# FFN input norm: per-token sum of squares and reciprocal root computed directly at full width, with the ones constant moved into the float32r constant tile

A Trainium2 kernel in Tile, reviewed for correctness before it was run.

## The reference

~~~python
import math
import jax
import jax.numpy as jnp
from jax import lax
import numpy as np
D_MODEL = 1024
BATCH = 1
SEQ = 512
DEPTH = 2
D_MIX = D_MODEL
HG_HEADS = 4
HG_DK = 64
HG_DV = 64
HG_QK = HG_HEADS * HG_DK
HG_W = HG_HEADS * HG_DV
GD_HEADS = 4
GD_DK = 128
GD_DV = 128
GD_QK = GD_HEADS * GD_DK
GD_W = GD_HEADS * GD_DV
RG_W = D_MIX - HG_W - GD_W
RG_BLOCKS = 4
RG_BD = RG_W // RG_BLOCKS
RG_C = 8.0
CONV_W = 4
D_FF = 2816
CHUNK = 64
EPS = 1e-6
SPLIT_SIZES = (HG_QK, HG_QK, HG_W, HG_W, GD_QK, GD_QK, GD_W, GD_W, GD_HEADS, GD_HEADS, RG_W, RG_W)
SPLIT_POINTS = tuple(int(p) for p in np.cumsum(SPLIT_SIZES)[:-1])
N_IN = int(sum(SPLIT_SIZES))
kernel_name = 'hybrid_hgrn2_gdn_rglru_macaron'
def rmsnorm(x, w):
    xf = x.astype(jnp.float32)
    y = xf * lax.rsqrt(jnp.mean(xf * xf, axis=-1, keepdims=True) + EPS)
    return (y * w.astype(jnp.float32)).astype(x.dtype)
def head_rmsnorm(o, w):
    return o * lax.rsqrt(jnp.mean(o * o, axis=-1, keepdims=True) + EPS) * w.astype(jnp.float32)
def l2norm(t):
    return t * lax.rsqrt(jnp.sum(t * t, axis=-1, keepdims=True) + EPS)
def causal_depthwise_conv(x, w):
    return lax.conv_general_dilated(
        x, w[:, None, :].astype(x.dtype), window_strides=(1,), padding=[(CONV_W - 1, 0)],
        dimension_numbers=('NWC', 'WIO', 'NWC'), feature_group_count=x.shape[-1])
def to_chunks(t):
    b, l, h, d = t.shape
    return t.reshape(b, l // CHUNK, CHUNK, h, d).transpose(1, 0, 3, 2, 4)
def from_chunks(t):
    n, b, h, c, d = t.shape
    return t.transpose(1, 0, 3, 2, 4).reshape(b, n * c, h, d)
def swiglu(h, w_gate, w_up, w_down):
    return (jax.nn.silu(h @ w_gate) * (h @ w_up)) @ w_down
def hgrn2_chunked(q, k, v, logf):
    qc, kc, vc, gc = to_chunks(q), to_chunks(k), to_chunks(v), to_chunks(logf)
    _, b, h, _, dk = qc.shape
    dv = vc.shape[-1]
    causal = jnp.tril(jnp.ones((CHUNK, CHUNK), dtype=bool))[:, :, None]
    def step(state, inp):
        qi, ki, vi, gi = inp
        cum = jnp.cumsum(gi, axis=2)
        diff = cum[:, :, :, None, :] - cum[:, :, None, :, :]
        decay = jnp.exp(jnp.where(causal, diff, -jnp.inf))
        scores = jnp.einsum('bhtd,bhsd,bhtsd->bhts', qi, ki, decay)
        o = (jnp.einsum('bhts,bhsv->bhtv', scores, vi)
             + jnp.einsum('bhtd,bhdv->bhtv', qi * jnp.exp(cum), state))
        last = cum[:, :, -1:, :]
        state = (state * jnp.exp(last[:, :, 0, :, None])
                 + jnp.einsum('bhsd,bhsv->bhdv', ki * jnp.exp(last - cum), vi))
        return state, o
    s0 = jnp.zeros((b, h, dk, dv), jnp.float32)
    _, o = lax.scan(step, s0, (qc, kc, vc, gc))
    return from_chunks(o)
def gated_delta_chunked(q, k, v, g, beta):
    qc, kc, vc = to_chunks(q), to_chunks(k), to_chunks(v)
    gc = to_chunks(g[..., None])[..., 0]
    bc = to_chunks(beta[..., None])[..., 0]
    _, b, h, _, dk = qc.shape
    dv = vc.shape[-1]
    incl = jnp.tril(jnp.ones((CHUNK, CHUNK), dtype=bool))
    strict = jnp.tril(jnp.ones((CHUNK, CHUNK), dtype=bool), k=-1)
    eye = jnp.eye(CHUNK, dtype=jnp.float32)
    def step(state, inp):
        qi, ki, vi, gi, bi = inp
        cum = jnp.cumsum(gi, axis=-1)
        decay = jnp.exp(jnp.where(incl, cum[..., :, None] - cum[..., None, :], -jnp.inf))
        kb = ki * bi[..., None]
        lower = jnp.where(strict, jnp.einsum('bhtd,bhsd->bhts', kb, ki) * decay, 0.0)
        rhs = jnp.concatenate([vi * bi[..., None], kb * jnp.exp(cum)[..., None]], axis=-1)
        sol = lax.linalg.triangular_solve(eye + lower, rhs, left_side=True, lower=True,
                                          unit_diagonal=True)
        u, w = sol[..., :dv], sol[..., dv:]
        v_new = u - jnp.einsum('bhtd,bhdv->bhtv', w, state)
        scores = jnp.einsum('bhtd,bhsd->bhts', qi, ki) * decay
        o = (jnp.einsum('bhtd,bhdv->bhtv', qi * jnp.exp(cum)[..., None], state)
             + jnp.einsum('bhts,bhsv->bhtv', scores, v_new))
        last = cum[..., -1:]
        state = (state * jnp.exp(last)[..., None]
                 + jnp.einsum('bhsd,bhsv->bhdv', ki * jnp.exp(last - cum)[..., None], v_new))
        return state, o
    s0 = jnp.zeros((b, h, dk, dv), jnp.float32)
    _, o = lax.scan(step, s0, (qc, kc, vc, gc, bc))
    return from_chunks(o)
def rg_lru(xc, wr, br, wi, bi, lam):
    b, l, _ = xc.shape
    xb = xc.reshape(b, l, RG_BLOCKS, RG_BD)
    r = jax.nn.sigmoid(jnp.einsum('blni,nio->blno', xb, wr.astype(jnp.float32)).reshape(b, l, RG_W)
                       + br.astype(jnp.float32))
    ig = jax.nn.sigmoid(jnp.einsum('blni,nio->blno', xb, wi.astype(jnp.float32)).reshape(b, l, RG_W)
                        + bi.astype(jnp.float32))
    log_a = -RG_C * r * jax.nn.softplus(-lam.astype(jnp.float32))
    a = jnp.exp(log_a)
    bx = jnp.sqrt(-jnp.expm1(2.0 * log_a)) * (ig * xc)
    def combine(c1, c2):
        a1, b1 = c1
        a2, b2 = c2
        return a1 * a2, a2 * b1 + b2
    _, hs = lax.associative_scan(combine, (a, bx), axis=1)
    return hs
def hybrid_mixer(h, lb, w_in, hg_norm_w, gd_conv_w, gd_a_log, gd_dt_bias, gd_norm_w,
                 rg_conv_w, rg_conv_b, rg_wr, rg_br, rg_wi, rg_bi, rg_lambda, w_out):
    b, l, _ = h.shape
    f32 = jnp.float32
    proj = (h @ w_in).astype(f32)
    (hg_q, hg_f, hg_i, hg_g, gd_q, gd_k, gd_v, gd_z, gd_b, gd_a,
     rg_x, rg_gate) = jnp.split(proj, SPLIT_POINTS, axis=-1)
    lbf = lb.reshape(HG_HEADS, HG_DK)
    q = jax.nn.silu(hg_q).reshape(b, l, HG_HEADS, HG_DK) * (HG_DK ** -0.5)
    f = lbf + (1.0 - lbf) * jax.nn.sigmoid(hg_f.reshape(b, l, HG_HEADS, HG_DK))
    o_hg = hgrn2_chunked(q, 1.0 - f, hg_i.reshape(b, l, HG_HEADS, HG_DV), jnp.log(f))
    o_hg = head_rmsnorm(o_hg, hg_norm_w) * jax.nn.silu(hg_g.reshape(b, l, HG_HEADS, HG_DV))
    qkv = jax.nn.silu(causal_depthwise_conv(jnp.concatenate([gd_q, gd_k, gd_v], axis=-1), gd_conv_w))
    cq, ck, cv = jnp.split(qkv, (GD_QK, 2 * GD_QK), axis=-1)
    cq = l2norm(cq.reshape(b, l, GD_HEADS, GD_DK)) * (GD_DK ** -0.5)
    ck = l2norm(ck.reshape(b, l, GD_HEADS, GD_DK))
    beta = jax.nn.sigmoid(gd_b)
    g = -jnp.exp(gd_a_log.astype(f32)) * jax.nn.softplus(gd_a + gd_dt_bias.astype(f32))
    o_gd = gated_delta_chunked(cq, ck, cv.reshape(b, l, GD_HEADS, GD_DV), g, beta)
    o_gd = head_rmsnorm(o_gd, gd_norm_w) * jax.nn.silu(gd_z.reshape(b, l, GD_HEADS, GD_DV))
    xc = causal_depthwise_conv(rg_x, rg_conv_w) + rg_conv_b.astype(f32)
    o_rg = rg_lru(xc, rg_wr, rg_br, rg_wi, rg_bi, rg_lambda) * jax.nn.gelu(rg_gate, approximate=True)
    y = jnp.concatenate([o_hg.reshape(b, l, HG_W), o_gd.reshape(b, l, GD_W), o_rg], axis=-1)
    return y.astype(h.dtype) @ w_out
def setup_inputs(seed: int = 0) -> dict:
    key = jax.random.key(seed)
    ks = jax.random.split(key, 32)
    f32 = jnp.float32
    def nrm(k, shape, scale):
        return jax.random.normal(k, shape, f32) * scale
    def gain(k, shape):
        return 1.0 + 0.02 * jax.random.normal(k, shape, f32)
    dt = jnp.exp(jax.random.uniform(ks[12], (DEPTH, GD_HEADS), f32, math.log(1e-3), math.log(1e-1)))
    a0 = jax.random.uniform(ks[19], (DEPTH, RG_W), f32, 0.9, 0.999) ** (1.0 / RG_C)
    return {
        'x': nrm(ks[0], (BATCH, SEQ, D_MODEL), 1.0),
        'norm_ffn1': gain(ks[1], (DEPTH, D_MODEL)),
        'ffn1_gate': nrm(ks[2], (DEPTH, D_MODEL, D_FF), D_MODEL ** -0.5),
        'ffn1_up': nrm(ks[3], (DEPTH, D_MODEL, D_FF), D_MODEL ** -0.5),
        'ffn1_down': nrm(ks[4], (DEPTH, D_FF, D_MODEL), D_FF ** -0.5),
        'norm_mix': gain(ks[5], (DEPTH, D_MODEL)),
        'w_in': nrm(ks[6], (DEPTH, D_MODEL, N_IN), D_MODEL ** -0.5),
        'hg_lb': nrm(ks[7], (DEPTH, HG_QK), 1.0),
        'hg_norm_w': gain(ks[8], (DEPTH, HG_DV)),
        'gd_conv_w': nrm(ks[9], (DEPTH, CONV_W, 2 * GD_QK + GD_W), CONV_W ** -0.5),
        'gd_a_log': jnp.log(jax.random.uniform(ks[10], (DEPTH, GD_HEADS), f32, 1.0, 16.0)),
        'gd_dt_bias': dt + jnp.log(-jnp.expm1(-dt)),
        'gd_norm_w': gain(ks[11], (DEPTH, GD_DV)),
        'rg_conv_w': nrm(ks[13], (DEPTH, CONV_W, RG_W), CONV_W ** -0.5),
        'rg_conv_b': nrm(ks[14], (DEPTH, RG_W), 0.02),
        'rg_wr': nrm(ks[15], (DEPTH, RG_BLOCKS, RG_BD, RG_BD), RG_BD ** -0.5),
        'rg_br': nrm(ks[16], (DEPTH, RG_W), 0.1),
        'rg_wi': nrm(ks[17], (DEPTH, RG_BLOCKS, RG_BD, RG_BD), RG_BD ** -0.5),
        'rg_bi': nrm(ks[18], (DEPTH, RG_W), 0.1),
        'rg_lambda': jnp.log(a0) - jnp.log1p(-a0),
        'w_out': nrm(ks[20], (DEPTH, D_MIX, D_MODEL), D_MIX ** -0.5),
        'norm_ffn2': gain(ks[21], (DEPTH, D_MODEL)),
        'ffn2_gate': nrm(ks[22], (DEPTH, D_MODEL, D_FF), D_MODEL ** -0.5),
        'ffn2_up': nrm(ks[23], (DEPTH, D_MODEL, D_FF), D_MODEL ** -0.5),
        'ffn2_down': nrm(ks[24], (DEPTH, D_FF, D_MODEL), D_FF ** -0.5),
        'norm_final': gain(ks[25], (D_MODEL,)),
    }
def reference(x, norm_ffn1, ffn1_gate, ffn1_up, ffn1_down, norm_mix, w_in, hg_lb, hg_norm_w,
              gd_conv_w, gd_a_log, gd_dt_bias, gd_norm_w, rg_conv_w, rg_conv_b, rg_wr, rg_br,
              rg_wi, rg_bi, rg_lambda, w_out, norm_ffn2, ffn2_gate, ffn2_up, ffn2_down, norm_final):
    lb_all = jnp.cumsum(jax.nn.softmax(hg_lb.astype(jnp.float32), axis=0), axis=0)
    lb_all = lb_all - lb_all[0]
    for layer in range(DEPTH):
        x = x + 0.5 * swiglu(rmsnorm(x, norm_ffn1[layer]), ffn1_gate[layer], ffn1_up[layer],
                             ffn1_down[layer])
        x = x + hybrid_mixer(rmsnorm(x, norm_mix[layer]), lb_all[layer], w_in[layer], hg_norm_w[layer],
                             gd_conv_w[layer], gd_a_log[layer], gd_dt_bias[layer], gd_norm_w[layer],
                             rg_conv_w[layer], rg_conv_b[layer], rg_wr[layer], rg_br[layer],
                             rg_wi[layer], rg_bi[layer], rg_lambda[layer], w_out[layer])
        x = x + 0.5 * swiglu(rmsnorm(x, norm_ffn2[layer]), ffn2_gate[layer], ffn2_up[layer],
                             ffn2_down[layer])
    return rmsnorm(x, norm_final)
_drawn_inputs = setup_inputs
def setup_inputs(seed=0):
    import zlib
    import numpy as np
    out = dict(_drawn_inputs(seed))
    spreads = {}
    factors = {'norm_ffn1': 3.942,
     'hg_norm_w': 29.483,
     'gd_norm_w': 21.944,
     'rg_br': 200.0,
     'rg_bi': 200.0,
     'norm_ffn2': 5.355,
     'norm_final': 22.068,
     'rg_conv_b': 53.352,
     'rg_lambda': 24.608,
     'rg_conv_w': 8.0,
     'rg_wr': 8.0,
     'rg_wi': 8.0}
    for name, (base, spread) in spreads.items():
        noise = np.random.default_rng([zlib.crc32(name.encode()), seed]).standard_normal(out[name].shape)
        drawn = base * np.exp(spread * noise) if base else spread * noise
        out[name] = jnp.asarray(drawn.astype(out[name].dtype))
    for name, factor in factors.items():
        out[name] = (out[name] * factor).astype(out[name].dtype)
    return out
~~~

## The kernel before

This version passed the check below.

Parts that the change does not touch are left out, as marked.

~~~python
import numpy as np
import concourse.bass as bass
from concourse import mybir
F32 = mybir.dt.float32
F32R = mybir.dt.float32r
I32 = mybir.dt.int32
AF = mybir.ActivationFunctionType
ALU = mybir.AluOpType
AX = mybir.AxisListType
PSUM = bass.MemoryType.PSUM
P = 128
L = 2
D = 1024
S = 512
KT = D // P
FF = 2816
FT = FF // P
NJ = S // P
THIRDS = ((0, 8), (8, 8), (16, 6))
N_GUD = [n for _, n in THIRDS]
EPS = 1e-6
NV = 264
LEVELS = (1, 2, 4, 8, 16, 32, 64)
MASKED = LEVELS[:5]
C_N1, C_NM, C_N2 = 0, 8, 16
C_CW = 24
C_RCW = C_CW + 48
C_RCB = C_RCW + 8
C_BR = C_RCB + 2
C_BI = C_BR + 2
C_LAM = C_BI + 2
C_LB = C_LAM + 2
C_HGW = C_LB + 2
C_GDW = C_HGW + 1
C_AL = C_GDW + 1
C_DT = C_AL + 4
NPC = C_DT + 4
NPAR = L * NPC + 8
K_ID = 0
K_GT = 128
K_ONE = 256
K_LE = 384
K_I16 = 512
K_I32 = 768
K_HALF = K_I32 + 128
K_LV = K_HALF + 2
NCST = K_LV + 64 * len(MASKED)
def bc(ap, n):
    return ap[:, :, None].to_broadcast([ap.shape[0], ap.shape[1], n])
class Slots:
    def __init__(self):
# ... lines 52 to 54 left out
    def due(self, w):
        event, n = w
        return event in self.at and self.now >= self.at[event] + n
    def add(self, line):
        self.sides.append([(None, 0), line])
# ... lines 60 to 73 left out
    def run(self, main):
        main = list(main)
        idle = 0
        while main or self.sides:
            for i, (need, line) in enumerate(main):
                if need is None or self.due(need):
                    del main[i]
                    for _ in line:
# ... lines 82 to 88 left out
class Trunk:
# ... lines 90 to 93 left out
    def nm(self, s):
        self.n += 1
        return f"{s}_{self.n}"
    def tile(self, pool, shape, dt, tag, bufs=None):
        kw = {} if bufs is None else {"bufs": bufs}
        return pool.tile(list(shape), dt, tag=tag, name=self.nm(tag), **kw)
    def bank(self, tag="mm", shape=(P, S)):
        if tag == "hx":
            return self.pair()[:, 0, 0:shape[1]]
        return self.tile(self.pp, shape, F32, tag, 3)
    def pair(self):
        return self.tile(self.pp, (P, 2, S), F32, "hx", 1)
    def tmp(self, shape=(P, S), tag="tmp", dt=F32):
        return self.tile(self.tp, shape, dt, tag)
    def small(self, n, tag="sm", dt=F32):
        return self.tile(self.sp, (P, n), dt, tag)
    def plan_weights(self):
        t, u = self.t, []
        for l in range(L):
            for f in range(2):
                if f == 1:
# ... lines 115 to 118 left out
                    for m in range(KT):
                        u.append((t["wout"][l, m], KT * P))
                for h, (m0, n) in enumerate(THIRDS):
                    for kind, m in ffn_order(h):
                        if kind == "gu":
# ... lines 124 to 133 left out
    def _load(self):
        src, n = self.units[len(self.loaded)]
        raw = self.tile(self.wp, (P, NWU), F32, "wraw", 3)
        self.nc.sync.dma_start(out=raw[:, 0:n], in_=src)
        self.loaded.append((raw, n))
    def begin(self):
        nc, x = self.nc, self.t["x"]
        z = self.tile(self.np_, (P, S), F32, "sq")
        nc.vector.memset(z[:, 0:S // 2], 0.0)
        ps = self.bank("mx")
        for _ in range(6):
            nc.tensor.matmul(ps[:, 0:S // 2], lhsT=z[:, 0:P], rhs=z[:, 0:S // 2], start=True, stop=True)
        half = KT * P // 2
        raws = [self.tile(self.wp, (P, NWU), F32, "wraw", 3) for _ in range(2)]
        def load(i, h, e=nc.sync):
            c = slice(h * half, (h + 1) * half)
            e.dma_start(out=raws[i][:, c], in_=self.units[i][0][:, c])
        def take(k, n=1):
            nc.sync.dma_start(out=self.x[:, k:k + n, :], in_=x[:, k:k + n, :])
        nc.scalar.dma_start(out=self.par, in_=self.t["par"])
        load(0, 0, nc.scalar)
# ... lines 155 to 173 left out
    def _split(self, j=None):
        i = len(self.ready) if j is None else j
        raw, n = self.loaded[i // 2]
        o = n // 2 * (i % 2)
        if i >= 2 * (len(self.units) - LAST):
            hi, lo = [self.tile(self.fp, (P, n // 2), F32R, f"{t}{i}") for t in ("khi", "klo")]
        else:
            hi = self.tile(self.wp, (P, NWU // 2), F32R, "whi")
            lo = self.tile(self.wp, (P, NWU // 2), F32R, "wlo")
        hi, lo, raw = hi[:, 0:n // 2], lo[:, 0:n // 2], raw[:, o:o + n // 2]
        self.nc.scalar.copy(hi, raw)
        self.nc.vector.tensor_tensor(lo, raw, hi.bitcast(F32), ALU.subtract)
        if j is None:
            self.ready.append((hi, lo))
        else:
            self.ready[j] = (hi, lo)
    def weights(self):
        i = self.used
# ... lines 192 to 195 left out
        self.used += 1
        return self.ready[2 * i:2 * i + 2]
    AHEAD_L = 2
    AHEAD_S = 2
    def behind(self, ins, last):
        if last is not None:
            info = mybir.DependencyInfo(mybir.DependencyClass.NoSync, mybir.DependencyReason.DATA)
            self.tc.add_manual_dep(ins.ins, last.ins.name, info, reason="one group at a time in a bank")
    def mm3(self, ps, w, x, order):
        for n, k in enumerate(order):
            self.mm3_step(ps, w, x, n, len(order), k)
    def mm3_step(self, ps, w, x, n, size, k):
        nc = self.nc
        half = size // 2
        i = n - half * (n // half)
        a, b = [t[:, i * P:(i + 1) * P] for t in w[n // half]]
        xh, xl = x[k]
        nc.tensor.matmul(ps, lhsT=a, rhs=xh, start=(n == 0), stop=False)
        nc.tensor.matmul(ps, lhsT=a, rhs=xl, start=False, stop=False)
        nc.tensor.matmul(ps, lhsT=b, rhs=xh, start=False, stop=(n == size - 1))
    def spare(self, i):
        return self.tile(self.ap_, (P, 4, S), F32, f"y{i}")
    def second(self, parts=(0, 1, 2, 3)):
        for i in parts:
            y = self.tile(self.ap_, (P, 4, S), F32R, f"y{i}")
            if i in (0, 3):
                for j in range(2):
                    self.Y[(0 if i == 0 else 6) + j] = (y[:, j, :], y[:, 2 + j, :])
            else:
                for j in range(4):
                    o = self.Y[2 + j] or (None, None)
                    self.Y[2 + j] = (y[:, j, :], o[1]) if i == 1 else (o[0], y[:, j, :])
    def parts(self, k, v):
        yh, yl = self.Y[k]
        self.nc.scalar.copy(yh, v)
        self.nc.vector.tensor_tensor(yl, v, yh.bitcast(F32), ALU.subtract)
    def rsqrt(self, y, v, n, scale, eps, out_scale=None):
        nc = self.nc
        u = self.small(n, "rs_u")
        nc.vector.tensor_scalar(u, v, 0.5 * scale, 0.5 * eps, ALU.mult, ALU.add)
        r = self.small(n, "rs_r")
        nc.vector.tensor_scalar(r.bitcast(I32), u.bitcast(I32), -0.5, float(0x5F3759DF - (1 << 22)),
                                ALU.mult, ALU.add)
        for i in range(2):
            h = self.small(n, "rs_s")
            nc.vector.tensor_tensor(h, r, r, ALU.mult)
            nc.vector.tensor_tensor(h, h, u, ALU.mult)
            r2 = y if i and out_scale is None else self.small(n, "rs_r")
            if i == 0:
                p = self.small(n, "rs_p")
                nc.vector.tensor_scalar(p, h, -1.5, 2.5, ALU.mult, ALU.add)
                nc.vector.tensor_tensor(h, h, p, ALU.mult)
            nc.vector.scalar_tensor_tensor(r2, h, (-1.875, -1.5)[i], r, ALU.add, ALU.mult)
            r = r2
        if out_scale is not None:
            nc.vector.tensor_scalar(y, r, out_scale, None, ALU.mult)
    def norm_begin(self):
        self.ssq = self.tile(self.np_, (P, S), F32, "ssq")
    def norm_add(self, k, c=slice(0, S)):
        nc = self.nc
        if k == 0:
            nc.scalar.activation(self.ssq, self.x[:, 0, :], AF.Square)
        else:
            sq = self.tile(self.np_, (P, S), F32, "sq")[:, c]
            nc.scalar.activation(sq, self.x[:, k, c], AF.Square)
            nc.vector.tensor_tensor(self.ssq[:, c], self.ssq[:, c], sq, ALU.add)
    def scaled(self, k, col):
        nc = self.nc
        w = self.par[:, col + k:col + k + 1]
        xh, xl = self.xh[:, k, :], self.xl[:, k, :]
        nc.scalar.activation(xh, self.x[:, k, :], AF.Copy, scale=w)
        nc.vector.scalar_tensor_tensor(xl, self.x[:, k, :], w, xh.bitcast(F32), ALU.mult, ALU.subtract)
    def norm_end(self, j0=0, n=NJ):
        rt = self.rstd(j0, n)
        return (rt,) + self.spread(rt, n)
    def rstd(self, j0, n, tag="hx"):
        nc = self.nc
        ps = self.bank(tag, (P, n))
        for j in range(n):
            nc.tensor.matmul(ps[:, j:j + 1], lhsT=self.ssq[:, (j0 + j) * P:(j0 + j + 1) * P],
                             rhs=self.one[:, 0:1], start=True, stop=True)
        rt = self.tile(self.np_, (P, NJ), F32, "rt", 2)[:, 0:n]
        self.rsqrt(rt, ps, n, 1.0 / D, EPS)
        return rt
    def spread(self, rt, n, tag="hx"):
        nc = self.nc
        hl = [self.small(n, f"sd_{t}", F32R) for t in "hl"]
        nc.vector.tensor_copy(hl[0], rt)
        nc.vector.tensor_tensor(hl[1], rt, hl[0].bitcast(F32), ALU.subtract)
        pb = self.bank(tag, (P, n * P))
        for j in range(n):
            for i in range(2):
                nc.tensor.matmul(pb[:, j * P:(j + 1) * P], lhsT=hl[i][:, j:j + 1].to_broadcast([P, P]),
                                 rhs=self.ident_r, start=(i == 0), stop=(i == 1))
        rb = self.tile(self.np_, (P, S), F32, "rb")[:, 0:n * P]
        nc.scalar.copy(rb, pb)
        return pb, rb
    def ffn(self, l, f, nxt):
        nc = self.nc
        rt, _, rb = self.norm_end()
        X = [(self.xh[:, k, :], self.xl[:, k, :]) for k in range(KT)]
        self.norm_begin()
        self.second()
        for h in range(3):
            if (l, f, h) == (0, 0, 1):
                self.rg_rates()
                self.lower_bounds()
                self.neg_rates()
            for kind, m in ffn_order(h):
                if kind == "gu":
                    pg, pu = self.bank(), self.bank("mx")
                    wg = self.weights()
                    both = l == 0 and f == 0 and m == 0
                    if both:
                        wu = self.weights()
                        for k in range(KT):
                            self.mm3_step(pg, wg, X, k, KT, k)
                            self.mm3_step(pu, wu, X, k, KT, k)
                    else:
                        self.mm3(pg, wg, X, range(KT))
                    g = self.tmp(tag="fg")
                    nc.vector.tensor_tensor(g, pg, rb, ALU.mult)
                    s = self.tmp(tag="fs")
                    nc.scalar.activation(s, g, AF.Silu)
                    if not both:
                        self.mm3(pu, self.weights(), X, range(KT))
                    u = self.tmp(tag="fu")
                    nc.vector.tensor_tensor(u, pu, rb, ALU.mult)
                    nc.vector.tensor_tensor(u, u, s, ALU.mult)
                    i = [m - m0 for m0, n in THIRDS if m0 <= m < m0 + n][0]
                    if h and m == THIRDS[h][0]:
                        late = (i, u)
                    else:
                        self.parts(i, u)
                elif nxt is None and m[0] == 2 and m[1] >= KT - LAST:
                    ws = (ws if m[1] > KT - LAST else []) + [self.weights()]
                    if m[1] == KT - 1:
                        self.last_down(ws)
                else:
                    third, mt = m
                    n = THIRDS[third][1]
                    pd = self.bank(("mm", "mx")[mt % 2])
                    self.mm3(pd, self.weights(), self.Y, range(n))
                    xm = self.x[:, mt, :]
                    nc.vector.scalar_tensor_tensor(xm, pd, 0.5, xm, ALU.mult, ALU.add)
                    if mt == KT - 1 and third < 2:
                        self.parts(*late)
                    if third == 2:
                        self.norm_add(mt)
                        if nxt is not None:
                            self.scaled(mt, nxt)
    def last_down(self, ws):
        nc = self.nc
        n = THIRDS[2][1]
        H = S // 2
        k0 = KT - LAST
        xw = self.tile(self.fp, (P, KT, S), F32, "xw")
        w = self.par[:, L * NPC:]
        out = self.t["out"]
        for k in range(k0):
            nc.scalar.activation(xw[:, k, :], self.x[:, k, :], AF.Copy, scale=w[:, k:k + 1])
        cs = (slice(0, H), slice(H, S))
        pr = self.pair()
        tok = [[pr[:, 0, :], pr[:, 1, :]], [self.bank("mx") for _ in range(2)]]
        def down(h, i):
            k, c = k0 + i, cs[h]
            pd = self.bank("mm", (P, H))
            for m in range(n):
                self.mm3_step(pd, ws[i], [(a[:, c], b[:, c]) for a, b in self.Y[0:n]], m, n, m)
# ... lines 365 to 368 left out
            self.norm_add(k, c)
            nc.scalar.activation(xw[:, k, c], xm, AF.Copy, scale=w[:, k:k + 1])
            yield
        def by_tokens(k):
            for j in range(2):
                nc.tensor.transpose(tok[j][k // 4][:, (k % 4) * P:(k % 4 + 1) * P],
                                    xw[:, k, H + j * P:H + (j + 1) * P], self.ident)
        with self.tc.manual_schedule(engines={mybir.EngineType.PE}):
            for i in range(LAST):
                for _ in down(0, i):
                    pass
            for i in range(LAST):
                line = down(1, i)
                next(line)
                if i == 2:
                    pb, _ = self.spread(rt, NJ // 2, "mx")
                    for a in range(0, KT, 2):
                        o = xw[:, a:a + 2, cs[0]]
                        nc.vector.tensor_tensor(o, o, pb[:, None, :].to_broadcast([P, 2, H]), ALU.mult)
                        (nc.sync, nc.scalar)[a // 2 % 2].dma_start(
                            out=out[:, 0, a * H:(a + 2) * H].rearrange("p (a t) -> p a t", a=2), in_=o)
                elif i == 3:
# ... lines 391 to 393 left out
                if i == 0:
                    rt = self.rstd(0, NJ // 2, "mm")
                elif i == 1:
                    for k in range(k0):
                        by_tokens(k)
            by_tokens(KT - 2)
            by_tokens(KT - 1)
            rt = self.rstd(NJ // 2, NJ // 2, "mm")
        for i in range(4):
            j, a = i % 2, i // 2
            o = self.tile(self.fp, (P, S), F32, f"ot{i}")
            if j:
                nc.vector.tensor_scalar(o, tok[j][a], rt[:, j:j + 1], None, ALU.mult)
            else:
                nc.scalar.activation(o, tok[j][a], AF.Copy, scale=rt[:, j:j + 1])
            (nc.scalar, nc.sync)[j].dma_start(out=out[:, 1, (2 * j + a) * S:(2 * j + a + 1) * S], in_=o)
    def log1pexp(self, y, v, n):
        nc = self.nc
        a = self.small(n, "sp_a")
        nc.vector.tensor_scalar(a, v, -1.0, None, ALU.mult)
        nc.vector.tensor_tensor(a, a, v, ALU.min)
        z = self.small(n, "sp_z")
        nc.scalar.activation(z, a, AF.Exp)
        q = self.small(n, "sp_q")
        nc.vector.tensor_scalar(q, z, 2.0, None, ALU.add)
        nc.vector.reciprocal(q, q)
        nc.vector.tensor_tensor(q, z, q, ALU.mult)
        w = self.small(n, "sp_w")
        nc.vector.tensor_tensor(w, q, q, ALU.mult)
        r = self.small(n, "sp_r")
        nc.vector.tensor_scalar(r, w, 2.0 / 17, 2.0 / 15, ALU.mult, ALU.add)
        for k in (13, 11, 9, 7, 5, 3, 1):
            nc.vector.tensor_tensor(r, r, w, ALU.mult)
            nc.vector.tensor_scalar(r, r, 2.0 / k, None, ALU.add)
        nc.vector.tensor_tensor(r, r, q, ALU.mult)
        m = self.small(n, "sp_m")
        nc.vector.tensor_scalar(m, v, 0.0, None, ALU.max)
        nc.vector.tensor_tensor(y, r, m, ALU.add)
    def lower_bounds(self):
        nc = self.nc
        a = [self.par[:, l * NPC + C_LB:l * NPC + C_LB + 2] for l in range(L)]
        mx = self.small(2, "lb_m")
        nc.vector.tensor_tensor(mx, a[0], a[1], ALU.max)
        e = []
        for l in range(L):
            d = self.small(2, f"lb_e{l}")
            nc.vector.tensor_tensor(d, a[l], mx, ALU.subtract)
            nc.scalar.activation(d, d, AF.Exp)
            e.append(d)
        s = self.small(2, "lb_s")
        nc.vector.tensor_tensor(s, e[0], e[1], ALU.add)
        nc.vector.reciprocal(s, s)
        for l in range(L):
            nc.vector.tensor_tensor(e[l], e[l], s, ALU.mult)
        self.lb = self.tile(self.cp, (P, 2 * L), F32, "lb")
        self.olb = self.tile(self.cp, (P, 2 * L), F32, "olb")
        c = self.small(2, "lb_c")
        nc.vector.tensor_tensor(c, e[0], e[1], ALU.add)
        nc.vector.tensor_tensor(self.lb[:, 0:2], e[0], e[0], ALU.subtract)
        nc.vector.tensor_tensor(self.lb[:, 2:4], c, e[0], ALU.subtract)
        nc.vector.tensor_scalar(self.olb, self.lb, -1.0, 1.0, ALU.mult, ALU.add)
    def rg_rates(self):
        nc = self.nc
        v = self.small(2 * L, "rr_v")
        for l in range(L):
            c = l * NPC + C_LAM
            nc.vector.tensor_scalar(v[:, 2 * l:2 * l + 2], self.par[:, c:c + 2], -1.0, None, ALU.mult)
        y = self.small(2 * L, "rr_y")
        self.log1pexp(y, v, 2 * L)
        self.rate = self.tile(self.cp, (P, 2 * L), F32, "rate")
        nc.vector.tensor_scalar(self.rate, y, -8.0, None, ALU.mult)
    def neg_rates(self):
        nc = self.nc
        self.nea = self.tile(self.cp, (P, 4 * L), F32, "nea")
# ... lines 468 to 471 left out
    def project(self, then, event=None):
        ps = self.bank()
        w = self.weights()
        for k in range(KT):
            self.mm3_step(ps, w, self.X, k, KT, k)
            if k % 2 and k < KT - 1:
                yield
        then(ps)
        if event is not None:
            self.sl.fire(event)
        yield
    def conv(self, ps, w, bias=None):
        nc = self.nc
        pad = self.tmp((P, S + 4))
        nc.gpsimd.memset(pad[:, 0:4], 0.0)
        nc.vector.tensor_tensor(pad[:, 4:], ps, self.rb, ALU.mult)
        c = self.tmp()
        if bias is None:
            nc.scalar.activation(c, pad[:, 4:], AF.Copy, scale=w[3])
        else:
            nc.scalar.activation(c, pad[:, 4:], AF.Identity, scale=w[3], bias=bias)
# ... lines 493 to 510 left out
    def mixer_in(self, l):
# ... lines 512 to 514 left out
        HV = self.tile(self.mp, (P, NJ, 256), F32, "hg_v")
        ba = self.tile(self.mp, (P, NJ, 8), F32, "ba")
# ... lines 517 to 572 left out
    def in_gd(self, l, m):
        c0 = l * NPC + C_CW + 4 * m
        def then(ps):
            if m == 0:
                self.Q = self.tile(self.mp, (P, 4, S), F32, "r_q")
# ... lines 578 to 589 left out
    def gdn_gates(self, l, ba):
# ... lines 591 to 594 left out
        self.beta = self.tile(self.mp, (P, 16), F32, "beta")
# ... lines 596 to 600 left out
        self.g = self.tile(self.mp, (P, 16), F32, "g")
# ... lines 602 to 606 left out
        parts = [self.tile(self.mp, (P, 4, S), F32R, t) for t in ("gd_v", "r_q")]
# ... lines 608 to 618 left out
        self.ex = self.tile(self.mp, (P, 3, 16), F32, "gex")
        self.nex = self.tile(self.mp, (P, 16), F32, "gnex")
        self.DT = self.tile(self.mp, (P, 16, P), F32, "DT")
# ... lines 622 to 645 left out
    def gtmp(self, shape=(P, 4, P)):
        return self.tile(self.mp, shape, F32, "gt", 4)
    def gdn_k(self):
# ... lines 649 to 651 left out
        self.Kn = self.tile(self.mp, (P, 4 * (NJ - 1), P), F32, "Kn")
        ksq = self.tile(self.mp, (P, 4, NJ), F32, "ksq")
# ... lines 654 to 674 left out
        self.bk = self.tile(self.mp, (P, 16), F32, "bk")
# ... lines 676 to 680 left out
        self.ik = self.tile(self.mp, (P, 4, NJ), F32, "ik")
# ... lines 682 to 684 left out
    def gdn_q(self):
        nc = self.nc
        qsq = self.tile(self.mp, (P, 4, NJ), F32, "qsq")
# ... lines 688 to 690 left out
        self.qe = self.tile(self.mp, (P, 16), F32, "qe")
# ... lines 692 to 702 left out
    def gdn_v(self):
        nc = self.nc
        for h in range(4):
            yield (f"gd{8 + h}", GAP)
            if h == 0:
                self.V = self.tile(self.mp, (P, 16, P), F32, "gd_v")
# ... lines 709 to 712 left out
    def gdn_solve(self):
        nc = self.nc
        LT = self.LT
        G = self.gtmp((P, 16, 16))
        dl, di = [self.tile(self.dp, (8, 16, 16, 16), F32, t) for t in ("dl", "di")]
# ... lines 718 to 723 left out
        for j in range(15):
            n = 15 - j
            t = self.tile(self.sp, (P, 16, 16), F32, "solve", 1)
# ... lines 727 to 808 left out
    def gdn_core(self):
# ... lines 810 to 814 left out
        X = self.X_
        st = None
        osq = self.tile(self.mp, (P, 16), F32, "osq")
        for c in range(NJ):
# ... lines 819 to 846 left out
            if c < NJ - 1:
# ... lines 848 to 851 left out
                s2 = self.tile(self.mp, (P, 4, P), F32, "state", bufs=2)
# ... lines 853 to 875 left out
        ro = self.tile(self.mp, (P, 16), F32, "ro")
# ... lines 877 to 903 left out
    def in_hf(self, l, i):
        nc = self.nc
        def then(ps):
            if i == 0:
                f, qk, sd = [self.tile(self.mp, (P, n), F32, t) for n, t in ((S, "hg_f"), (2 * S, "hg_qk"), (2 * S, "hg_sd"))]
            else:
                v = self.tile(self.mp, (P, 4 * S), F32, "gd_v")
                f, qk, sd = self.tile(self.mp, (P, S), F32, "hg1f"), v[:, 0:2 * S], v[:, 2 * S:]
            self.hg[i] = d = dict(f=f, qk=qk, q=qk[:, 0:S], k=qk[:, S:], sd=sd, tot=f)
            d["sc"] = self.tile(self.mp, (P, S // 2), F32, "hg_sc", bufs=2)
            nc.vector.memset(sd.rearrange("p (g t) -> p g t", t=P)[:, :, 0:96], 0.0)
            d["kk"] = f[:, 0:(NJ - 1) * P].rearrange("p (j c) -> p j c", c=P)
            d["st"] = self.tile(self.mp, (P, NJ - 1, P), F32, f"hg_st{i}")
# ... lines 917 to 930 left out
    def hgrn_level(self, i, H):
# ... lines 932 to 936 left out
        elif H > 1:
# ... lines 938 to 942 left out
            t2 = self.tile(self.mp, (P, (S // 4, S // 2)[j < 1]), F32, f"hg_t{j}{i}")[:, 0:nb]
# ... lines 944 to 949 left out
        if H <= 16:
# ... lines 951 to 961 left out
            if H == 0:
                nc.vector.tensor_tensor(d["sc"].rearrange("p (e t) -> p e t", e=2), ps[:, :, 0:NJ * n],
                                        self.i32[:, None, :].to_broadcast([P, 2, NJ * n]), ALU.mult)
                return
            m = NJ * n // H
            lv = self.lvl[:, MASKED.index(H), :].bitcast(I32).rearrange("p (m h) -> p m h", h=H)
# ... lines 968 to 970 left out
            if H == 16:
                sc = d["sc"].rearrange("p (g t) -> p g t", t=32)
                for o in range(0, P, 32):
                    nc.scalar.copy(st[o:o + 32, :, o:o + 32], sc[o:o + 32])
            return
        pt = ps.rearrange("p e (j t) -> p (e j) t", t=P)
        for j in range(NJ):
# ... lines 978 to 983 left out
        for o in range(0, P, 2 * H):
            nc.scalar.copy(st[o:o + H, :, o + H:o + 2 * H], pt[o:o + H, :, o + H:o + 2 * H])
    def hgrn_state(self, i, V):
        nc = self.nc
# ... lines 988 to 990 left out
        for j in range(NJ - 1):
            nc.tensor.transpose(ps[:, j, :], d["k"][:, j * P:(j + 1) * P], self.ident)
        nc.scalar.copy(kk, ps)
        nc.gpsimd.memset(st, 0.0)
        yield 2
        ps = self.pair()[:, 0, 0:(NJ - 1) * 64].rearrange("p (j v) -> p j v", v=64)
# ... lines 997 to 1000 left out
        for e in range(2):
            r = slice(64 * e, 64 * e + 64)
            nc.scalar.copy(st[r, 0, r], ps[r, 0, :])
            for j in range(1, NJ - 1):
                nc.vector.scalar_tensor_tensor(st[r, j, r], st[r, j - 1, r], d["tot"][r, j:j + 1], ps[r, j, :],
                                               ALU.mult, ALU.add)
    def hgrn_sum(self, i, V, osq):
# ... lines 1008 to 1020 left out
        ot = d["k"]
        nc.scalar.copy(ot, po)
        yield 2
        pt = self.pair()[:, 0, :].rearrange("p (j t) -> p j t", t=P)
        for j in range(NJ):
            nc.tensor.transpose(pt[:, j, :], ot[:, j * P:(j + 1) * P], self.ident)
        nc.scalar.copy(V[:, :, i * P:(i + 1) * P], pt)
        sq = d["q"].rearrange("p (j t) -> p j t", j=NJ)
        nc.scalar.activation(sq, pt, AF.Square)
        nc.vector.tensor_reduce(osq.rearrange("p (j h) -> p j h", h=4)[:, :, 2 * i:2 * i + 2],
                                sq.rearrange("p j (h v) -> p j h v", h=2), AX.X, ALU.add)
    def hgrn(self, i, V):
        yield (f"hq{i}", 2 + i)
        if i == 1:
            self.hgo = self.tile(self.mp, (P, 16), F32, "hg_osq")
# ... lines 1036 to 1042 left out
    def hgrn_norm(self, V):
        yield ("hg0", 0)
        yield ("hg1", 0)
        ro = self.tile(self.mp, (P, 16), F32, "hg_ro")
        self.rsqrt(ro, self.hgo, 16, 1.0 / 64, 64 * EPS)
        for j in range(NJ):
            o = V[:, j, :].rearrange("p (h v) -> p h v", h=4)
            self.nc.vector.tensor_tensor(o, o, bc(ro[:, 4 * j:4 * j + 4], 64), ALU.mult)
        self.sl.fire("hgv")
    def in_hg(self, l, i):
        def then(ps):
            g = self.hgg[i] = self.hgqk[:, S:] if i == 0 else self.tile(self.mp, (P, S), F32, "hg1f")
            self.nc.vector.tensor_tensor(g, ps, self.rb, ALU.mult)
            self.silu(g, g)
        self.hgg = getattr(self, "hgg", {})
        return self.project(then, f"hg_g{i}")
    def hgrn_out(self, l, V):
        nc = self.nc
# ... lines 1061 to 1063 left out
        for i in range(2):
# ... lines 1065 to 1068 left out
            for j in range(NJ):
                nc.tensor.transpose(pt[:, j, :], V[:, j, i * P:(i + 1) * P], self.ident)
            self.out_parts(i, pt.rearrange("p a b -> p (a b)"), self.hgg[i], self.par[:, c0 + C_HGW:c0 + C_HGW + 1])
        self.sl.fire("hgy")
    def in_rx(self, l, i):
        col = lambda c: self.par[:, l * NPC + c:l * NPC + c + 1]
        def then(ps):
            self.rx[i] = self.conv(ps, [col(C_RCW + 4 * i + j) for j in range(4)], col(C_RCB + i))
        self.rx = getattr(self, "rx", {})
        return self.project(then, f"rx{i}")
    def in_rg(self, l, i):
        def then(ps):
            if i == 0:
                v = self.tile(self.mp, (P, S), F32, "hg_f")
            else:
                self.hgqk = self.tile(self.mp, (P, 2 * S), F32, "hg_qk")
                v = self.hgqk[:, 0:S]
            self.rgl[i] = v
            self.nc.vector.tensor_tensor(v, ps, self.rb, ALU.mult)
            self.nc.scalar.activation(v, v, AF.Gelu_apprx_tanh)
        self.rgl = getattr(self, "rgl", {})
        return self.project(then, f"rg{i}")
    def rglru(self, l):
        nc = self.nc
        c0 = l * NPC
        col = lambda c: self.par[:, c0 + c:c0 + c + 1]
        yield ("merged", 0)
        ra = self.spare(1)
        r, a = ra[:, 0:2, :], ra[:, 2:4, :]
        bx = []
        for i in range(2):
            yield (f"rx{i}", GAP)
            xc = self.rx[i]
            if i == 0:
                igs = self.tile(self.mp, (P, 2, S), F32, "hg_sd")
# ... lines 1104 to 1108 left out
            for n, cb, s in ((0, C_BR, r[:, i, :]), (1, C_BI, ig)):
                nc.scalar.activation(s, pr[:, n, :], AF.Sigmoid, bias=col(cb + i))
            nc.vector.tensor_tensor(ig, ig, xc, ALU.mult)
            bx.append(ig)
            nc.vector.tensor_scalar(r[:, i, :], r[:, i, :], self.rate[:, 2 * l + i:2 * l + i + 1], None, ALU.mult)
        yield ("rg1", 0)
        nc.scalar.activation(a, r, AF.Exp)
        nc.scalar.activation(r, r, AF.Tanh, scale=-1.0)
        for i in range(2):
            a2 = self.tmp()
            nc.vector.tensor_tensor(a2, a[:, i, :], a[:, i, :], ALU.mult)
            nc.vector.scalar_tensor_tensor(r[:, i, :], a2, 1.0, r[:, i, :], ALU.add, ALU.mult)
        nc.scalar.activation(r, r, AF.Sqrt)
        for i in range(2):
            nc.vector.tensor_tensor(bx[i], bx[i], r[:, i, :], ALU.mult)
            h = r[:, i, :]
            nc.vector.tensor_tensor_scan(h, a[:, i, :], bx[i], 0.0, ALU.mult, ALU.add)
            nc.vector.tensor_tensor(bx[i], h, self.rgl[i], ALU.mult)
        self.sl.fire("rg")
        yield ("chain", 0)
        self.second((3,))
        for i in range(2):
            self.parts(6 + i, bx[i])
        yield ("hgy", 0)
        self.sl.fire("y")
    def run(self):
        tc, nc, t = self.tc, self.nc, self.t
        from contextlib import ExitStack
        with ExitStack() as es:
            pool = lambda n, b, **k: es.enter_context(tc.tile_pool(name=n, bufs=b, **k))
            self.cp = pool("const", 1)
            self.wp = pool("weights", 5)
            self.np_ = pool("norm", 1)
            self.sp = pool("small", 2)
            self.ap_ = pool("acts", 1)
            self.pp = pool("ps", 3, space=PSUM)
            self.dp = pool("dram", 2, space=bass.MemoryType.DRAM)
            self.plan_weights()
            self.x = self.tile(self.ap_, (P, KT, S), F32, "x")
            self.par = self.tile(self.cp, (P, NPAR), F32, "par")
            self.xh = self.tile(self.ap_, (P, KT, S), F32R, "xh")
            self.xl = self.tile(self.ap_, (P, KT, S), F32R, "xl")
            self.begin()
            self.one_r = self.tile(self.cp, (P, 2 * P), F32R, "cst_r")
            nc.gpsimd.dma_start(out=self.one_r, in_=t["cst"][:, 0:2 * P])
            self.ident_r, self.gt_r = self.one_r[:, K_ID:K_ID + P], self.one_r[:, K_GT:K_GT + P]
            self.ident, self.gt = self.ident_r.bitcast(F32), self.gt_r.bitcast(F32)
            cst = self.tile(self.cp, (P, NCST - 2 * P), F32, "cst")
            nc.sync.dma_start(out=cst, in_=t["cst"][:, 2 * P:])
            col = lambda k, n: cst[:, k - 2 * P:k - 2 * P + n]
            self.one, self.le, self.i32 = [col(k, P) for k in (K_ONE, K_LE, K_I32)]
            self.i16 = col(K_I16, 256).rearrange("p (a b) -> p a b", a=16)
            self.half = [col(K_HALF + i, 1) for i in range(2)]
            self.lvl = col(K_LV, 64 * len(MASKED)).rearrange("p (a b) -> p a b", b=P // 2)
            self.rgw = self.tile(self.cp, (P, L, 2, 2, P), F32, "rgw")
            nc.sync.dma_start(out=self.rgw, in_=t["rgw"])
            self.norm_begin()
            for k in range(KT):
                self.norm_add(k)
            for l in range(L):
                c0 = l * NPC
                with tc.tile_pool(name=f"f0{l}", bufs=2) as self.tp:
                    self.ffn(l, 0, c0 + C_NM)
                with tc.tile_pool(name=f"mt{l}", bufs=4) as self.tp, tc.tile_pool(name=f"mx{l}", bufs=1) as self.mp:
                    self.mixer(l, c0 + C_N2)
                with tc.tile_pool(name=f"f1{l}", bufs=2) as self.tp, tc.tile_pool(name=f"fin{l}", bufs=1) as self.fp:
                    self.ffn(l, 1, NPC + C_N1 if l + 1 < L else None)
def ffn_order(h):
    m0, n = THIRDS[h]
    o = [("gu", m0)]
    if h:
        o += [("d", (h - 1, m)) for m in range(KT)]
    o += [("gu", m) for m in range(m0 + 1, m0 + n)]
    if h == len(THIRDS) - 1:
        o += [("d", (h, m)) for m in range(KT)]
    return o
NWU = 1056
LAST = 4
Y_ORDER = (0, 1, 6, 7, 2, 3, 4, 5)
MIX_ORDER = [12, 13, 14, 15, 3, 1, 2, 0, 8, 9, 10, 11, 16, 17, 18, 19, 24, 25, 26, 27, 6, 7, 20, 21, 22, 23]
KIND = {i: ("gd", i - 8, None) for i in range(8, 20)}
KIND.update({0: ("hq", 0, None), 1: ("hq", 1, None), 2: ("hf", 0, None), 3: ("hf", 1, None)})
KIND.update({6: ("hg", 0, None), 7: ("hg", 1, None), 24: ("rx", 0, None), 25: ("rx", 1, None)})
KIND.update({26: ("rg", 0, None), 27: ("rg", 1, None)})
KIND.update({20 + h: ("z", h, "states") for h in range(4)})
GAP = 4
SOLVE = 24
def layouts(a):
# ... lines 1197 to 1216 left out
    rg = np.zeros((P, L, 2, 2, P), f)
    for n, s in enumerate(("rg_wr", "rg_wi")):
        for b in range(4):
            o = 64 * (b % 2)
# ... lines 1221 to 1223 left out
    for l in range(L):
        p = par[:, l * NPC:(l + 1) * NPC]
        for col, n in ((C_N1, "norm_ffn1"), (C_NM, "norm_mix"), (C_N2, "norm_ffn2")):
            p[:, col:col + 8] = a[n][l].reshape(8, P).T
        p[:, C_CW:C_CW + 48] = a["gd_conv_w"][l].reshape(4, 12, P).transpose(2, 1, 0).reshape(P, 48)
        p[:, C_RCW:C_RCW + 8] = a["rg_conv_w"][l].reshape(4, 2, P).transpose(2, 1, 0).reshape(P, 8)
        for col, n in ((C_RCB, "rg_conv_b"), (C_BR, "rg_br"), (C_BI, "rg_bi"), (C_LAM, "rg_lambda"), (C_LB, "hg_lb")):
            p[:, col:col + 2] = a[n][l].reshape(2, P).T
        p[:, C_HGW] = np.tile(a["hg_norm_w"][l], 2)
        p[:, C_GDW] = a["gd_norm_w"][l]
# ... lines 1234 to 1236 left out
    r["par"] = par
    cst = np.zeros((P, NCST), f)
    i = np.arange(P)
    cst[:, K_ID:K_ID + P] = np.eye(P)
    cst[:, K_ONE:K_ONE + P] = 1
    cst[:, K_LE:K_LE + P] = i[:, None] <= i[None]
    cst[:, K_GT:K_GT + P] = i[:, None] > i[None]
    cst[:, K_I16:K_I16 + 256] = np.eye(16).reshape(-1)
    s, t = i[:, None] % 32, i[None, :32]
    cst[:, K_I32:K_I32 + P] = np.tile(s == t, NJ)
    cst[:, K_HALF] = i % 32 < 16
    cst[:, K_HALF + 1] = i % 32 >= 16
    for n, H in enumerate(MASKED):
        m = (s // (2 * H) == t // (2 * H)) & (s % (2 * H) < H) & (t % (2 * H) >= H)
        m = m[:, np.nonzero(t[0] % (2 * H) >= H)[0]]
        cst[:, K_LV + n * 64:K_LV + (n + 1) * 64] = np.tile(m, NJ)
    r["cst"] = cst
    return r
def kernel(**inputs):
    import concourse.bacc as bacc
# ... lines 1257 to 1260 left out
    t = {n: nc.dram_tensor("in_" + n, a.shape, F32, kind="ExternalInput").ap() for n, a in arrays.items()}
    t["out"] = nc.dram_tensor("out_0_dram", (P, 2, KT * S // 2), F32, kind="ExternalOutput").ap()
# ... lines 1263 to 1267 left out
    b = o[:, 1].reshape(P, NJ // 2, D).transpose(1, 0, 2).reshape(S // 2, D)
    return np.concatenate([a, b])[None]
~~~

## The change

Before each FFN, the reciprocal RMS of every token is needed on all 128 partitions. The old path reduced to a narrow token-major column, took the root there, and spread it back with further matmuls. The new `norm_wide` splits `ssq` into two float32r parts and multiplies each by an all-ones matrix, so the sum arrives already broadcast as [128, 512]; the root is then taken at full width straight into `rb`. To supply a float32r ones matrix, the constant tile `cst_r` grows from two blocks to three, and `rsqrt` accepts an allocator for its scratch tiles.

~~~diff
--- before.py
+++ after.py
@@ -228,22 +228,22 @@
     def parts(self, k, v):
         yh, yl = self.Y[k]
         self.nc.scalar.copy(yh, v)
         self.nc.vector.tensor_tensor(yl, v, yh.bitcast(F32), ALU.subtract)
-    def rsqrt(self, y, v, n, scale, eps, out_scale=None):
-        nc = self.nc
-        u = self.small(n, "rs_u")
+    def rsqrt(self, y, v, n, scale, eps, out_scale=None, new=None):
+        nc, new = self.nc, new or self.small
+        u = new(n, "rs_u")
         nc.vector.tensor_scalar(u, v, 0.5 * scale, 0.5 * eps, ALU.mult, ALU.add)
-        r = self.small(n, "rs_r")
+        r = new(n, "rs_r")
         nc.vector.tensor_scalar(r.bitcast(I32), u.bitcast(I32), -0.5, float(0x5F3759DF - (1 << 22)),
                                 ALU.mult, ALU.add)
         for i in range(2):
-            h = self.small(n, "rs_s")
+            h = new(n, "rs_s")
             nc.vector.tensor_tensor(h, r, r, ALU.mult)
             nc.vector.tensor_tensor(h, h, u, ALU.mult)
-            r2 = y if i and out_scale is None else self.small(n, "rs_r")
+            r2 = y if i and out_scale is None else new(n, "rs_r")
             if i == 0:
-                p = self.small(n, "rs_p")
+                p = new(n, "rs_p")
                 nc.vector.tensor_scalar(p, h, -1.5, 2.5, ALU.mult, ALU.add)
                 nc.vector.tensor_tensor(h, h, p, ALU.mult)
             nc.vector.scalar_tensor_tensor(r2, h, (-1.875, -1.5)[i], r, ALU.add, ALU.mult)
             r = r2
@@ -264,11 +264,20 @@
         w = self.par[:, col + k:col + k + 1]
         xh, xl = self.xh[:, k, :], self.xl[:, k, :]
         nc.scalar.activation(xh, self.x[:, k, :], AF.Copy, scale=w)
         nc.vector.scalar_tensor_tensor(xl, self.x[:, k, :], w, xh.bitcast(F32), ALU.mult, ALU.subtract)
-    def norm_end(self, j0=0, n=NJ):
-        rt = self.rstd(j0, n)
-        return (rt,) + self.spread(rt, n)
+    def norm_wide(self):
+        nc = self.nc
+        w = lambda t, dt=F32: self.tile(self.tp, (P, S), dt, t, 2 if t == "rs_r" else 1)
+        hi, lo = w("nh", F32R), w("nl", F32R)
+        nc.scalar.copy(hi, self.ssq)
+        nc.vector.tensor_tensor(lo, self.ssq, hi.bitcast(F32), ALU.subtract)
+        ps = self.bank("hx", (P, S))
+        for i, v in enumerate((hi, lo)):
+            nc.tensor.matmul(ps, lhsT=self.one_r, rhs=v, start=(i == 0), stop=(i == 1))
+        rb = self.tile(self.np_, (P, S), F32, "rb")
+        self.rsqrt(rb, ps, S, 1.0 / D, EPS, new=lambda n, t: w(t))
+        return rb
     def rstd(self, j0, n, tag="hx"):
         nc = self.nc
         ps = self.bank(tag, (P, n))
         for j in range(n):
@@ -291,9 +300,9 @@
         nc.scalar.copy(rb, pb)
         return pb, rb
     def ffn(self, l, f, nxt):
         nc = self.nc
-        rt, _, rb = self.norm_end()
+        rb = self.norm_wide()
         X = [(self.xh[:, k, :], self.xl[:, k, :]) for k in range(KT)]
         self.norm_begin()
         self.second()
         for h in range(3):
@@ -1148,16 +1157,16 @@
             self.par = self.tile(self.cp, (P, NPAR), F32, "par")
             self.xh = self.tile(self.ap_, (P, KT, S), F32R, "xh")
             self.xl = self.tile(self.ap_, (P, KT, S), F32R, "xl")
             self.begin()
-            self.one_r = self.tile(self.cp, (P, 2 * P), F32R, "cst_r")
-            nc.gpsimd.dma_start(out=self.one_r, in_=t["cst"][:, 0:2 * P])
-            self.ident_r, self.gt_r = self.one_r[:, K_ID:K_ID + P], self.one_r[:, K_GT:K_GT + P]
-            self.ident, self.gt = self.ident_r.bitcast(F32), self.gt_r.bitcast(F32)
-            cst = self.tile(self.cp, (P, NCST - 2 * P), F32, "cst")
-            nc.sync.dma_start(out=cst, in_=t["cst"][:, 2 * P:])
-            col = lambda k, n: cst[:, k - 2 * P:k - 2 * P + n]
-            self.one, self.le, self.i32 = [col(k, P) for k in (K_ONE, K_LE, K_I32)]
+            cr = self.tile(self.cp, (P, 3 * P), F32R, "cst_r")
+            nc.gpsimd.dma_start(out=cr, in_=t["cst"][:, 0:3 * P])
+            self.ident_r, self.gt_r, self.one_r = [cr[:, k:k + P] for k in (K_ID, K_GT, K_ONE)]
+            self.ident, self.gt, self.one = [v.bitcast(F32) for v in (self.ident_r, self.gt_r, self.one_r)]
+            cst = self.tile(self.cp, (P, NCST - 3 * P), F32, "cst")
+            nc.sync.dma_start(out=cst, in_=t["cst"][:, 3 * P:])
+            col = lambda k, n: cst[:, k - 3 * P:k - 3 * P + n]
+            self.le, self.i32 = [col(k, P) for k in (K_LE, K_I32)]
             self.i16 = col(K_I16, 256).rearrange("p (a b) -> p a b", a=16)
             self.half = [col(K_HALF + i, 1) for i in range(2)]
             self.lvl = col(K_LV, 64 * len(MASKED)).rearrange("p (a b) -> p a b", b=P // 2)
             self.rgw = self.tile(self.cp, (P, L, 2, 2, P), F32, "rgw")
~~~

## The check

The check is the build for the chip, then a run in the instruction-level simulator with its race detector on. The run must end, and the outputs must be finite and agree with the reference within bounds. The ways it can end:

A. it passes
B. a data race: two accesses to the same memory (SBUF, PSUM or DRAM) that nothing orders, a PSUM bank conflict among them
C. a semaphore race: a wait that different increments can meet, or an increment or clear that is not ordered with a wait and can change what the wait sees
D. deadlock or hang: instructions wait on each other for ever, whether the build finds the cycle, the simulator stops, or the run times out
E. NaN or inf turns up in an output or on the way
F. wrong values: finite, but they differ from the reference by more than the check allows
G. a read of memory that was never written or still holds another tile's data, or an access out of bounds
H. the build refuses the kernel: no space, an operand or instruction that the hardware rules do not allow, or a check of the builder such as low-precision accumulation
I. the chip stops the program with an error

## The review, before the run

**SBUF space, the tightest count.** `norm_wide` adds seven [128, 512] fp32 slots to `self.tp`: `nh`, `nl`, `rs_u`, two `rs_r`, `rs_s` and `rs_p`. That is 14,336 B per partition.
- The FFN pool goes from 12,288 to 26,624 B.
- The worst moment is layer 1, FFN 2, where `fin1` is also open. It holds `xw` at 16,384 B, 16 `khi`/`klo` tiles of 384 columns at 24,576 B, and four `ot` tiles at 8,192 B, which is 49,152 B. The two pools together need 75,776 B.
- The outer pools come to about 135,400 B: acts 81,920, weights 33,792, constants about 9,950, norm about 6,200, small a few KB.
- The total is about 211,200 B. The Trainium skill's SBUF page gives roughly 208 KiB usable, or 212,992 B.
- The mixer gives an independent bound, because it sits on the same outer pools and already built. Its visible tags (`r_q`, `gd_v`, `DT`, four `gt`, `Kn`, `state`, the `hg_*` tiles, four `tmp`) sum to at least about 76,000 B, more than 75,776.
- It fits, narrowly. `cst_r` plus `cst` keep the same total size.

**Slots inside `rsqrt`.**
- `rs_r` has two slots. The seed takes one and the first refinement the other; the second refinement writes `y`, since `r2 = y if i and out_scale is None`. No third tile is created.
- `rs_s` has one slot and two tiles. The second `h` is written only after the first one's last read, the `scalar_tensor_tensor` that makes `r2`. That is program order on VectorE, so there is no cycle.
- `rs_u` and `rs_p` are each allocated once per pool.
- These tags live in `self.tp`; the small versions stay in `self.sp`, so sizes do not mix. Callers without `new` still get `self.small`.

**`rb` and `ssq`.** Each has one slot in `np_`.
- The new `rb` is first written by the last `rsqrt` instruction, after every reader of the previous `rb` in program order.
- `norm_begin()` follows `norm_wide()`. The new `ssq` is written much later by `norm_add(0)`, after `nh` and `nl` have been read out of the old one. Tile orders both.

**PSUM.** `self.bank("hx", (P, S))` is half of the two-bank pair. One group of two matmuls (`start=(i == 0), stop=(i == 1)`) fills all 512 fp32 columns, exactly one bank. The only reader is the first `tensor_scalar`. The budget stays 3 + 3 + 2 = 8 banks.

**Layout.** With a [128, 128] ones `lhsT`, every output partition p holds the sum over q of `ssq[q, t]`. This is the broadcast layout `rb` needs, and `scale=1/D` is unchanged.

**Constants.** `K_ID`, `K_GT` and `K_ONE` are 0, 128 and 256, so `cr[:, k:k + P]` picks the right blocks. `col` now subtracts `3 * P`, and `K_LE = 384` maps to 0. The cast to float32r stays on `nc.gpsimd.dma_start`, the issuer the skill's DMA page requires for casts. Ones are exact, so the bitcast `self.one` is still right for `rstd`.

**Numerics.** `hi` and `lo` are produced as in `parts`. Products with 1.0 add no rounding beyond the small rounding of `lo`, and accumulation is fp32. The integer seed and both refinements run elementwise as before. All elements are written, so no NaN source appears.

**Operands.** A 128×128 float32r stationary operand with 512 moving columns is the shape `mm3` already uses. Both parts are written as float32r by ScalarE and VectorE.

**Least trusted place.** `norm_end` is deleted while part of `mixer_in` is not shown. `self.rb` and a token-major `rt` must come from there. If it still called `norm_end`, the build would stop with a missing attribute. `rstd` and `spread` remain with their "hx" defaults, which suits direct calls, and the FFN body no longer mentions `rt`. Next comes the SBUF margin of one or two KB.

Chances: A 82%, B 1%, C 1%, D 2%, E 1%, F 3%, G 1%, H 9%, I 0%.

Forecast: A

## The result

The version passed the check. It also gave the right result on a Trainium2 chip.

## An earlier try

An earlier version of this change deadlocked:

~~~text
DeadlockException: Deadlock detected!
Tile rs_r_35_179 (needed by I-183, InstTensorScalarPtr from kernel.py::248) is waiting for a slot of tag 'rs_r' of pool 'f00' (bufs=1); all of that tag's slots are held by rs_r_33_174.
Tile mm_84_422 (needed by I-434, InstMatmult from kernel.py::213) is waiting for a slot of tag 'mm' of pool 'ps' (bufs=3); all of that tag's slots are held by mm_43_193, mm_54_264, mm_69_343.
Tile mx_85_423 (needed by I-472, InstMatmult from kernel.py::213) is waiting for a slot of tag 'mx' of pool 'ps' (bufs=3); all of that tag's slots are held by mx_44_194, mx_55_265, mx_70_344.
Tile wraw_108_541 (needed by I-542, InstDMACopy from kernel.py::137) is waiting for a slot of tag 'wraw' of pool 'weights' (bufs=3); all of that tag's slots are held by wraw_101_503, wraw_86_424, wraw_93_462.
Tile whi_96_468 (needed by I-470, InstTensorCopy from kernel.py::184) is waiting for a slot of tag 'whi' of pool 'weights' (bufs=5); all of that tag's slots are held by whi_79_385, whi_81_389, whi_87_426, whi_89_430, whi_94_464.
If the tiles on a line above must be live at the same time, raise bufs= for their tag or give some of them another tag.
[cut]
~~~

From that version to this one:

~~~diff
--- before.py
+++ after.py
@@ -261,19 +261,19 @@
             nc.vector.tensor_tensor(self.ssq[:, c], self.ssq[:, c], sq, ALU.add)
     def scaled(self, k, col):
         nc = self.nc
         w = self.par[:, col + k:col + k + 1]
         xh, xl = self.xh[:, k, :], self.xl[:, k, :]
         nc.scalar.activation(xh, self.x[:, k, :], AF.Copy, scale=w)
         nc.vector.scalar_tensor_tensor(xl, self.x[:, k, :], w, xh.bitcast(F32), ALU.mult, ALU.subtract)
     def norm_wide(self):
         nc = self.nc
-        w = lambda t, dt=F32: self.tile(self.tp, (P, S), dt, t, 1)
+        w = lambda t, dt=F32: self.tile(self.tp, (P, S), dt, t, 2 if t == "rs_r" else 1)
         hi, lo = w("nh", F32R), w("nl", F32R)
         nc.scalar.copy(hi, self.ssq)
         nc.vector.tensor_tensor(lo, self.ssq, hi.bitcast(F32), ALU.subtract)
         ps = self.bank("hx", (P, S))
         for i, v in enumerate((hi, lo)):
             nc.tensor.matmul(ps, lhsT=self.one_r, rhs=v, start=(i == 0), stop=(i == 1))
         rb = self.tile(self.np_, (P, S), F32, "rb")
         self.rsqrt(rb, ps, S, 1.0 / D, EPS, new=lambda n, t: w(t))
         return rb
~~~

## Which parts matter

Each of these was run through the same check:

- the change without its part at lines 1152 to 1159 (from `self.one_r = self.tile(self.cp, (P, 2 * P), F32R, "cst_r")`) of the kernel before: was refused by the build ("AssertionError: matmul output partition dimension mismatch: expected 256 (lhsT free dimension), but got 128 /   line 1273, in kernel: Trunk(tc, t).run() /   line 1180, in run: self.ffn(l, 0, c0 + C_NM)")

## Why

**The slots of `rs_r` decide whether this version runs.** In `rsqrt` the first `rs_r` tile receives the seed from `nc.vector.tensor_scalar(r.bitcast(I32), u.bitcast(I32), ...)`. On the first refinement trip `r2` is a second tile of the same tag. Its first write is `nc.vector.scalar_tensor_tensor(r2, h, (-1.875, -1.5)[i], r, ALU.add, ALU.mult)`, which also reads the seed.

The seed therefore cannot be released before that instruction, and the instruction cannot start without a slot for `r2`. Two slots are the minimum. The second trip writes `y`, because `out_scale` is None, so no third tile appears. The line that settles it is `2 if t == "rs_r" else 1`.

**The earlier try gave every tag one slot and deadlocked there.** The holder is `rs_r_33_174`, the seed, which comes first in code order. The waiter is `rs_r_35_179`, needed at `kernel.py::248`, the `scalar_tensor_tensor` line. The numbers agree with one call: seed 33, `rs_s` 34, `r2` 35. The waiter needs a slot whose holder is freed only after the waiter's own instruction, so it waits on itself.

The `mm` and `mx` lines of the message come later in code order and fit as consequences. Without `rb`, `nc.vector.tensor_tensor(g, pg, rb, ALU.mult)` and its `pu` twin cannot empty the banks. The `whi` and `wraw` lines fit weights piling up behind the blocked matmuls. The only change from that version to this one is the slot count, and this one passes.

**One slot is enough for `rs_s`.** Two `h` tiles exist, but the second is first written by `nc.vector.tensor_tensor(h, r, r, ALU.mult)`, which reads `r2` and not the old `h`. The old tile's last reader is the earlier `scalar_tensor_tensor`. `rs_u` and `rs_p` are each created once per call, and each FFN pool sees one call.

**The ones matrix must be exactly 128 columns.** `lhsT=self.one_r` sets the number of output partitions. With the constant block left as before, `one_r` is the 256-column tile of identity and `gt`, and the build refused it: "expected 256 (lhsT free dimension), but got 128". The new code makes `one_r` the block at `K_ONE`, with `cst` and `col` shifted by `3 * P` together. Shifting only one of them would misplace `le`, `i32` and the masks (not run).

**The sum keeps its precision through the split.** `hi` is the rounded `ssq`, and `lo` is formed from `hi.bitcast(F32)`, so it carries the remainder, itself rounded to float32r. Multiplying by ones and accumulating both in one group (`start=(i == 0), stop=(i == 1)`) gives every partition the token's total. Dropping `lo` would leave a single rounded operand; whether the check would notice was not run.

**`ssq` and `rb` are reused in a safe order.** `norm_begin()` rebinds `self.ssq` only after `norm_wide()` has read the old tile. Swapping the two calls would read an unwritten tile (not run). The new `rb` is first written by the last `rsqrt` instruction and shares one slot with its predecessor, so Tile orders it after the old readers.

**Space.** The build accepted the seven extra [128, 512] slots, so they fit. The exact margin is not shown.

**Not settled.** The evidence does not show how close the output comes to the error bound, nor whether the wide root is faster than the old reduce-and-spread path.

## On a chip

A simulator pass alone would leave open whether the hardware's float32r matmul keeps the `hi`/`lo` split accurate enough; here that is closed by the stated result that this version was also right on a Trainium2 chip. How close the values came to the bound and how long the kernel took rest on nothing shown.

## The review in hindsight

The forecast was right. The deciding step was the slot count inside `rsqrt`: "`rs_r` has two slots. The seed takes one and the first refinement the other; the second refinement writes `y`". The earlier try confirms it, since one slot deadlocked at exactly the instruction that writes `r2`.

The treatment of `rs_s` was equally sound. It checked that the second tile is written only after the first one's last read, which is the difference between the tag that needs two slots and the one that needs one.

The review did not spell out why two is the minimum for `rs_r`, namely that one instruction reads the old tile and first-writes the new one. Saying so would have shown that the special case in the lambda is what the change depends on. Its 9% on H rested mainly on SBUF space and on `mixer_in`, part of which is not shown; the build closed both. The constant offsets and the 128-column `lhsT` were checked, and the run with that part left out shows that the width of `lhsT` mattered; no run tested the offsets alone.

## What to carry to other kernels

When scratch tiles move to a pool with fewer slots, find every instruction that first-writes a tile while still reading an older tile of the same tag; such a tag needs at least two slots. For a tag meant to keep one slot, check that no read or write of the old tile is in the instruction that first writes the new tile, or depends on that instruction. When a constant becomes a matmul's `lhsT`, check that its free width equals the output's partition count, and move every offset derived from the constant's layout with it.
